# A change to a kernel

A Trainium2 kernel in raw Bass. Each change is traced through the code before it is run; then its result is given, and at the end why.

## The inputs

From the reference program:

~~~python
D_MODEL = 1024
BATCH = 1
SEQ = 256
DEPTH = 2
N_A_LAYERS = DEPTH // 2
N_B_LAYERS = DEPTH - N_A_LAYERS
N_DENSE = (DEPTH + 1) // 2
N_MOE = DEPTH // 2
D_RNN = D_MODEL
N_LRU_BLOCKS = 8
LRU_BW = D_RNN // N_LRU_BLOCKS
CONV_W = 4
LRU_C = 8.0
N_HEADS = 16
HEAD_DIM = 64
D_ATTN = N_HEADS * HEAD_DIM
Q_BLOCK = 128
D_FF = 2816
N_EXPERTS = 8
TOP_K = 2
D_EXP = 3584
EPS = 1e-6
kernel_name = "yoco_rglru_fox_moe_hybrid"
_drawn_inputs = setup_inputs
def setup_inputs(seed: int = 0) -> dict:
    key = jax.random.key(seed)
    ks = jax.random.split(key, 24)
    f32 = jnp.float32
    def nrm(k, shape, fan_in):
        return jax.random.normal(k, shape, f32) * (fan_in ** -0.5)
    x = jax.random.normal(ks[0], (BATCH, SEQ, D_MODEL), f32)
    norm_g = 1.0 + 0.02 * jax.random.normal(ks[1], (DEPTH, 2, D_MODEL), f32)
    lru_w_in = nrm(ks[2], (N_A_LAYERS, D_MODEL, 2 * D_RNN), D_MODEL)
    lru_conv_w = nrm(ks[3], (N_A_LAYERS, CONV_W, D_RNN), CONV_W)
    lru_conv_b = 0.02 * jax.random.normal(ks[4], (N_A_LAYERS, D_RNN), f32)
    lru_gate_w = nrm(ks[5], (N_A_LAYERS, 2, N_LRU_BLOCKS, LRU_BW, LRU_BW), LRU_BW)
    lru_gate_b = 0.1 * jax.random.normal(ks[6], (N_A_LAYERS, 2, D_RNN), f32)
    u = jax.random.uniform(ks[7], (N_A_LAYERS, D_RNN), f32, minval=0.9, maxval=0.999)
    s = u ** (1.0 / LRU_C)
    lru_lambda = jnp.log(s) - jnp.log1p(-s)
    lru_w_out = nrm(ks[8], (N_A_LAYERS, D_RNN, D_MODEL), D_RNN)
    kv_norm_g = 1.0 + 0.02 * jax.random.normal(ks[9], (D_MODEL,), f32)
    w_kvf = nrm(ks[10], (D_MODEL, 2 * D_ATTN + N_HEADS), D_MODEL)
    b_f = 3.0 + 0.5 * jax.random.normal(ks[11], (N_HEADS,), f32)
    fox_w_qg = nrm(ks[12], (N_B_LAYERS, D_MODEL, 2 * D_ATTN), D_MODEL)
    fox_w_o = nrm(ks[13], (N_B_LAYERS, D_ATTN, D_MODEL), D_ATTN)
    mlp_w_gu = nrm(ks[14], (N_DENSE, D_MODEL, 2 * D_FF), D_MODEL)
    mlp_w_down = nrm(ks[15], (N_DENSE, D_FF, D_MODEL), D_FF)
    moe_router = nrm(ks[16], (N_MOE, D_MODEL, N_EXPERTS), D_MODEL)
    moe_w_gu = nrm(ks[17], (N_MOE, N_EXPERTS, D_MODEL, 2 * D_EXP), D_MODEL)
    moe_w_down = nrm(ks[18], (N_MOE, N_EXPERTS, D_EXP, D_MODEL), D_EXP)
    final_norm_g = 1.0 + 0.02 * jax.random.normal(ks[19], (D_MODEL,), f32)
    return {"x": x, "norm_g": norm_g, "lru_w_in": lru_w_in, "lru_conv_w": lru_conv_w,
            "lru_conv_b": lru_conv_b, "lru_gate_w": lru_gate_w, "lru_gate_b": lru_gate_b,
            "lru_lambda": lru_lambda, "lru_w_out": lru_w_out, "kv_norm_g": kv_norm_g,
            "w_kvf": w_kvf, "b_f": b_f, "fox_w_qg": fox_w_qg, "fox_w_o": fox_w_o,
            "mlp_w_gu": mlp_w_gu, "mlp_w_down": mlp_w_down, "moe_router": moe_router,
            "moe_w_gu": moe_w_gu, "moe_w_down": moe_w_down, "final_norm_g": final_norm_g}
def setup_inputs(seed=0):
    import zlib
    import numpy as np
    out = dict(_drawn_inputs(seed))
    spreads = {}
    factors = {'kv_norm_g': 3.728, 'final_norm_g': 2.83}
    for name, (base, spread) in spreads.items():
        noise = np.random.default_rng([zlib.crc32(name.encode()), seed]).standard_normal(out[name].shape)
        drawn = base * np.exp(spread * noise) if base else spread * noise
        out[name] = __import__('jax').numpy.asarray(drawn.astype(out[name].dtype))
    for name, factor in factors.items():
        out[name] = (out[name] * factor).astype(out[name].dtype)
    return out
~~~

## The kernel

This version passes the check below. Parts that the changes do not touch are left out, as marked.

~~~python
from contextlib import ExitStack
import concourse.bass as bass
from concourse import mybir
P = 128
D = 1024
T = 256
NT = T // P
KD = D // P
NHEADS = 16
HD = D // NHEADS
D_FF = 2816
D_EXP = 3584
NE = 8
EPS = 1e-6
# ... lines 15 to 21 left out
HALF = D // 2
# ... lines 23 to 28 left out
U_K, U_Q, U_G, U_O = U_V + 4, U_V + 8, U_V + 12, U_V + 16
U_MOE = U_O + 4
JU = 42
J6 = JU // RAW
NPAIR = 4
WIDE = 1024
G_AT, U_AT, D_AT = (0, 8, 20, 32), (4, 12, 24, 34), (16, 28, 36, 40)
GU_UNITS, D_UNITS = (4, 4, 4, 2), (4, 4, 4, 2)
# ... lines 37 to 45 left out
R_NORM, R_KVN, R_CB, R_CW, R_GB, R_LAM, R_END = 0, 32, 40, 48, 80, 96, 104
def yoco_kernel(nc, x_in, norm_g, lru_w_in, lru_conv_w, lru_conv_b, lru_gate_w, lru_gate_b, lru_lambda,
# ... lines 48 to 52 left out
    with ctx:
        def sb(name, shape, dt=f32, into=ctx):
            return into.enter_context(nc.sbuf_tensor(name, shape, dt))
        def sem(name):
            return ctx.enter_context(nc.semaphore(name))
# ... lines 58 to 60 left out
        act_hi = sb("act_hi", [P, KD, T], f32r)
        act_lo = sb("act_lo", [P, KD, T], f32r)
# ... lines 63 to 65 left out
        xs = sb("xs", [P, NT, D])
# ... lines 67 to 69 left out
        before = sb("before", [P, P])
# ... lines 71 to 81 left out
        ss = sb("ss", [P, 4, NT])
        msq = sb("msq", [P, 4, NT])
        rstd = sb("rstd", [P, 4, NT])
        neghalf = sb("neghalf", [P, NT])
# ... lines 86 to 90 left out
        pinv = sb("pinv", [P, PS, NT])
        route = sb("route", [P, 12, NT, NE])
        top8 = sb("top8", [P, NT, 8])
        rcol = sb("rcol", [P, 4, NT])
# ... lines 95 to 100 stand in the diff
        row_i = sb("row_i", [P, 2, NT], i32)
        prod = sb("prod", [P, 2, NT, NE])
        gate_t = sb("gate_t", [P, 2, NT])
        first_row = sb("first_row", [P, NT, NE])
        zeros = sb("zeros", [P, D])
# ... lines 106 to 108 left out
        gate_l = sb("gate_l", [P, NT])
# ... lines 110 to 118 left out
        th = xs[:, :, :].rearrange("p t d -> p (t d)").rearrange("p (c n) -> p c n", c=KD)
        with ExitStack() as att:
            k_T = sb("k_T", [P, KD, T], f32, att)
            q_T = sb("q_T", [P, KD, T], f32, att)
            v_sb = sb("v_sb", [P, NT, D], f32, att)
# ... lines 124 to 130 left out
        with ExitStack() as ffn:
# ... lines 132 to 135 left out
            tok = sb("tok", [P, D], f32, ffn)
            y_sb = sb("y_sb", [P, D], f32, ffn)
            sel = sb("sel", [P, NT, P], f32r, ffn)
            sel_f = sb("sel_f", [P, NT, P], f32, ffn)
            sel_T = sb("sel_T", [P, T], f32r, ffn)
            gfin_bc = sb("gfin_bc", [P, D], f32, ffn)
            gmoe_bc = sb("gmoe_bc", [P, D], f32, ffn)
            xs_g = sb("xs_g", [P, NT, D], f32, ffn)
# ... lines 144 to 151 stand in the diff
        y_rows = nc.dram_tensor("y_rows", (ROWS, D), f32, kind="Internal").ap()
        raw_full = [sem(f"raw_full{i}") for i in range(RAW)]
        hi_done, lo_done, unit_used = sem("hi_done"), sem("lo_done"), sem("unit_used")
        x0_loaded, x1_loaded, rows_loaded, bf_loaded, gatew_loaded = (sem(n) for n in ("x0_loaded", "x1_loaded", "rows_loaded", "bf_loaded", "gatew_loaded"))
        first_hi, first_lo, rstd0_ready, msq0_ready = sem("first_hi"), sem("first_lo"), sem("rstd0_ready"), sem("msq0_ready")
        smallw_loaded, gfin_loaded, stored = (sem(n) for n in ("smallw_loaded", "gfin_loaded", "stored"))
        blank, consts = sem("blank"), sem("consts")
        rows_T, cols_ready = sem("rows_T"), sem("cols_ready")
        small_hi, small_lo = sem("small_hi"), sem("small_lo")
        lam_abs, lam_exp = sem("lam_abs"), sem("lam_exp")
        sq_act, sq_dve, msq_ready, rstd_ready, xs_ready = (sem(n) for n in ("sq_act", "sq_dve", "msq_ready", "rstd_ready", "xs_ready"))
        ms_ready, rms_ready, xs_act_ready, w_part, d_part, hT_done = (sem(n) for n in ("ms_ready", "rms_ready", "xs_act_ready", "w_part", "d_part", "hT_done"))
        norm_T, act_hi_done, act_lo_done = sem("norm_T"), sem("act_hi_done"), sem("act_lo_done")
        link_v = sem("link_v")
        tap_ready, xc_ready, gates_done, half_ready = (sem(n) for n in ("tap_ready", "xc_ready", "gates_done", "half_ready"))
        sig_done, loga_ready, decay_done, bx_done, sqrt_done, gelu_done = (sem(n) for n in ("sig_done", "loga_ready", "decay_done", "bx_done", "sqrt_done", "gelu_done"))
        yl_ready, alt_hi_done, alt_lo_done, x_added = (sem(n) for n in ("yl_ready", "alt_hi_done", "alt_lo_done", "x_added"))
        silu_done, h_done, hid_hi_done, hid_lo_done = (sem(n) for n in ("silu_done", "h_done", "hid_hi_done", "hid_lo_done"))
        f_done, f_abs, f_exp, c_blank, c_ready, c_hi_done, c_lo_done, c_sel_ready = (sem(n) for n in ("f_done", "f_abs", "f_exp", "c_blank", "c_ready", "c_hi_done", "c_lo_done", "c_sel_ready"))
        k_ready, v_ready, q_ready, tg_ready = (sem(n) for n in ("k_ready", "v_ready", "q_ready", "tg_ready"))
        s_done, s_ready, p_exp, p_norm, pt_done, pt_ready, pv_done, o_ready, g_done = (sem(n) for n in ("s_done", "s_ready", "p_exp", "p_norm", "pt_done", "pt_ready", "pv_done", "o_ready", "g_done"))
        logits_done, o_part, v1_ready, e_ready, mask_ready, rank_done, njobs_ready = (sem(n) for n in ("logits_done", "o_part", "v1_ready", "e_ready", "mask_ready", "rank_done", "njobs_ready"))
        xs_hi_done, src_ready = sem("xs_hi_done"), sem("src_ready")
        sq3_act, sq3_dve, rstd3_ready, xT_done, xT_copied, xg_ready = (sem(n) for n in ("sq3_act", "sq3_dve", "rstd3_ready", "xT_done", "xT_copied", "xg_ready"))
        sel_built, gathered, tok_hi_done, tok_lo_done = (sem(n) for n in ("sel_built", "gathered", "tok_hi_done", "tok_lo_done"))
        zeros_ready, tok_blank, y_blank, gmoe_loaded, xsg_ready, rows_ready, tok_sent = (sem(n) for n in ("zeros_ready", "tok_blank", "y_blank", "gmoe_loaded", "xsg_ready", "rows_ready", "tok_sent"))
        tok_loaded, tok_T, y_free, y_stored, y_most_stored, moe_added = (sem(n) for n in ("tok_loaded", "tok_T", "y_free", "y_stored", "y_most_stored", "moe_added"))
# ... lines 179 to 185 stand in the diff
            return w.rearrange("(k p) n -> p k n", p=P)[:, 4 * k_half:4 * k_half + 4, HALF * col_half:HALF * col_half + HALF]
        w_in, w_out, w_gu, w_dn = lru_w_in[0], lru_w_out[0], mlp_w_gu[0], mlp_w_down[0]
        w_qg, w_o = fox_w_qg[0], fox_w_o[0]
        dn_v = w_dn.rearrange("(k p) n -> p k n", p=P)
# ... lines 190 to 195 left out
        def moe_slot(g):
            s = (U_MOE % SPL, (U_MOE + 1) % SPL, (U_MOE + 2) % SPL, SPL)[g % MSPL]
            if s < SPL:
                return w_hi[:, s, :], w_lo[:, s, :]
            return alt_hi[:].rearrange("p c n -> p (c n)"), alt_lo[:].rearrange("p c n -> p (c n)")
        block = ctx.enter_context(nc.Block())
        @block.sync
        def _(sp):
            def load(u, n, width, src):
                if not (isinstance(n, int) and u + RAW * n < RAW):
                    sp.wait_ge(lo_done, units(u, n) - RAW + 1)
                dst = raw[:, u % RAW, :].rearrange("p (k n) -> p k n", n=width)
                sp.dma_start(dst, src).then_inc(raw_full[u % RAW], 16)
            sp.dma_start(x[:, 0, :], x_in[0, 0:P, :]).then_inc(x0_loaded, 16)
            sp.dma_start(x[:, 1, :], x_in[0, P:2 * P, :]).then_inc(x1_loaded, 16)
            for c in range(8):
                load(U_XB + c, 0, 256, cols256(w_in, c))
                if c == 3:
                    sp.dma_start(gate_w[:, :, :], lru_gate_w[0].rearrange("g n d e -> d (g n) e")).then_inc(gatew_loaded, 16)
# ... lines 215 to 218 left out
            with sp.Fori(0, (PAIRS - 1) // 2) as i:
                for m in range(2):
# ... lines 221 to 223 left out
                    load(u + 2, i, D, dn_v[:, bass.ds(4 * i + 2 * m, 2), :])
            load(U_V - 1, 0, D, dn_v[:, 2 * PAIRS - 2:2 * PAIRS, :])
            for c in range(4):
                load(U_V + c, 0, HALF, square(w_kvf[:, D:2 * D], c // 2, c % 2))
# ... lines 228 to 231 left out
            for c in range(4):
                load(U_O + c, 0, HALF, square(w_o, c % 2, c // 2))
            def expert_unit(e, k):
                for p in range(NPAIR):
                    n = GU_UNITS[p]
                    for at, part in ((G_AT[p], 0), (U_AT[p], D_EXP)):
                        if at <= k < at + n:
                            kt, width = (2, WIDE) if n == 4 else (4, 512)
                            lo = part + WIDE * p
                            return e_gu[e][:, kt * (k - at):kt * (k - at) + kt, lo:lo + width], width
                    if D_AT[p] <= k < D_AT[p] + D_UNITS[p]:
                        return e_dn[e][:, 4 * p + k - D_AT[p]:4 * p + k - D_AT[p] + 1, :], UW
            def expert(j, e, first, last):
                for k in range(first, last):
                    src, width = expert_unit(e, k)
                    load(U_MOE + k, J6 * j, width, src)
            with sp.Fori(0, NE) as j:
                expert(j, j, 0, JU)
            sp.wait_ge(njobs_ready, 1)
            pair = sp.value_load(last_pair[0:1, 0:1], min_val=NE // 2 - 1, max_val=NE - 1)
            with sp.If(pair > NE // 2 - 1):
# ... lines 253 to 261 stand in the diff
            g.memset(ident[:], 0.0).then_inc(blank, 1)
            g.memset(ones[:], 1.0).then_inc(blank, 1)
            g.memset(mask2[:], 0.0).then_inc(blank, 1)
            g.memset(neghalf[:], -0.5).then_inc(blank, 1)
            g.iota(iota[:], [[1, P]], base=0, channel_multiplier=0,
# ... lines 267 to 276 left out
            def inverse_rms(n):
                for t in range(NT):
                    pool.wait_ge(ms_ready, 2 * (n - 1) + t + 1)
                    g.tensor_tensor(rstd[:, n, t:t + 1], msq[:, n, t:t + 1], neghalf[:, 0:1], ALU.pow).then_inc(rms_ready, 1)
            g.memset(zeros[:], 0.0).then_inc(zeros_ready, 1)
            for t, (squared, ready) in enumerate(((sq_act, rstd0_ready), (sq_dve, rstd_ready))):
                pool.wait_ge(squared, 1)
                g.tensor_scalar(msq[:, 0, t:t + 1], ss[:, 0, t:t + 1], 1.0 / D, EPS, ALU.mult, ALU.add).then_inc(msq0_ready, 1)
                pool.wait_ge(msq0_ready, t + 1)
                g.tensor_tensor(rstd[:, 0, t:t + 1], msq[:, 0, t:t + 1], neghalf[:, 0:1], ALU.pow).then_inc(ready, 1)
            pool.dma_start(wf_raw[:], w_kvf.rearrange("(k p) n -> p k n", p=P)[:, :, 2 * D:]).then_inc(smallw_loaded, 16)
# ... lines 288 to 291 left out
            pool.wait_ge(unit_used, U_FF + 5)
# ... lines 293 to 295 left out
            pool.wait_ge(unit_used, U_K + 1)
# ... lines 297 to 300 left out
            pool.dma_start(gfin_bc[:], final_norm_g.partition_broadcast(P)).then_inc(gfin_loaded, 16)
            pool.wait_ge(gmoe_loaded, 16)
            for half in range(2):
                w = slice(HALF * half, HALF * half + HALF)
                for t in range(NT):
                    pool.wait_ge(x_added, 9 + 2 * half + t)
                    if half:
                        pool.wait_ge(sq3_dve, t + 1)
                        g.tensor_tensor(rstd3[:, t:t + 1], ms3[:, 1, t:t + 1], neghalf[:, 0:1], ALU.pow).then_inc(rstd3_ready, 1)
# ... lines 310 to 320 left out
            pair = pool.value_load(last_pair[0:1, 0:1], min_val=NE // 2 - 1, max_val=NE - 1)
            pool.wait_ge(y_stored, 32 * pair + 17)
            g.tensor_tensor(zeros[:, 0:2], neghalf[:], neghalf[:], ALU.add).then_inc(y_most_stored, 1)
            pool.wait_ge(y_most_stored, 1)
            for t in range(NT):
# ... lines 326 to 336 stand in the diff
            def split_hi(u, n=0):
                act.wait_ge(raw_full[u % RAW], raw_count(u, n))
                if not (isinstance(n, int) and u + RAW * n < SPL):
                    act.wait_ge(unit_used, units(u, n) - SPL + 1)
                a.activation(w_hi[:, u % SPL, :], raw[:, u % RAW, :], ACT.Copy).then_inc(hi_done, 1)
            def squares(n):
                a.activation(xs[:, 0, :], x[:, 0, :], ACT.Square, accum_out=ss[:, n, 0:1]).then_inc(sq_act, 1)
            def norm_hi(gain, hi):
                for c in range(KD):
                    if c % 2 == 0:
                        act.wait_ge(norm_T, c // 2 + 1)
                    a.activation(hi[:, c, :], bank[c // 2][:, (c % 2) * T:(c % 2 + 1) * T], ACT.Copy,
                                 scale=cols[:, gain + c:gain + c + 1]).then_inc(act_hi_done, 1)
            def block_hi(n, t, gain, hi):
                for c in range(KD):
                    if c % 2 == 0:
                        act.wait_ge(norm_T, 4 + 8 * (n - 1) + 4 * t + c // 2 + 1)
                    lo = (c % 2) * T + t * P
                    a.activation(hi[:, c, t * P:(t + 1) * P], bank[4 + c // 2][:, lo:lo + P], ACT.Copy,
                                 scale=cols[:, gain + c:gain + c + 1]).then_inc(act_hi_done, 1)
            def scale_half(n):
                act.wait_ge(rms_ready, 2 * n)
                a.activation(xs[:, 1, HALF:], x[:, 1, HALF:], ACT.Copy, scale=rstd[:, n, 1:2]).then_inc(xs_act_ready, 1)
# ... lines 360 to 375 left out
            a.activation(lam_s[:, 1, :], lam_s[:, 0, :], ACT.Exp, scale=-1.0).then_inc(lam_exp, 1)
            def last_tap(u):
                act.wait_ge(unit_used, u + 1)
# ... lines 379 to 383 left out
            def gate_tanhs(j):
                act.wait_ge(half_ready, 1)
                for c in (2 * j, 2 * j + 1):
# ... lines 387 to 389 left out
                    a.activation(th[:, c, :], bank[c % 4][:, 0:T], ACT.Tanh, scale=0.5, bias=half_gb[:, c:c + 1]).then_inc(sig_done, 1)
                    a.activation(i_sb[:, j % 2, c % 2, :], bank[c % 4][:, T:2 * T], ACT.Tanh, scale=0.5,
                                 bias=half_gb[:, KD + c:KD + c + 1]).then_inc(sig_done, 1)
            def decays(h):
                part = slice(4 * h, 4 * h + 4)
                act.wait_ge(loga_ready, h + 1)
                a.activation(decay[:, part, :], th[:, part, :], ACT.Exp, scale=-2.0).then_inc(decay_done, 1)
                act.wait_ge(decay_done, 2 * h + 1)
                a.activation(th[:, part, :], th[:, part, :], ACT.Tanh).then_inc(decay_done, 1)
            def half_sqrt(h):
                part = slice(4 * h, 4 * h + 4)
                act.wait_ge(decay_done, 2 * h + 2)
                a.activation(th[:, part, :], th[:, part, :], ACT.Sqrt, scale=0.25).then_inc(sqrt_done, 1)
            def gelu_unit(c):
                act.wait_ge(unit_used, U_GB + c + 1)
# ... lines 405 to 447 left out
            def ff_silu(u_gate, n, p, m):
                act.wait_ge(unit_used, units(u_gate, n) + 1)
# ... lines 450 to 454 left out
            act.wait_ge(unit_used, U_FF + 1)
# ... lines 456 to 460 left out
            with act.Fori(0, (PAIRS - 1) // 2) as i:
                for m in (1, 2):
# ... lines 463 to 467 left out
                    act.wait_ge(unit_used, units(u, i))
# ... lines 469 to 475 left out
            for k in range(1, 13):
                if k == 2:
                    act.wait_ge(act_lo_done, 5 * KD)
                    for c in range(KD):
                        a.activation(act_hi[:, c, :], bank[4 + c // 2][:, (c % 2) * T:(c % 2 + 1) * T], ACT.Copy,
                                     scale=cols[:, R_NORM + 2 * KD + c:R_NORM + 2 * KD + c + 1]).then_inc(act_hi_done, 1)
                if k == 5:
                    act.wait_ge(f_abs, 1)
                    a.activation(f_s[:, 2, :], f_s[:, 1, :], ACT.Exp, scale=-1.0).then_inc(f_exp, 1)
                if k == 9:
                    act.wait_ge(c_ready, 1)
                    act.wait_ge(c_blank, 1)
                    for row in (0, 64):
                        a.activation(c_neg[row:row + NHEADS, :], f_s[:, 0, :], ACT.Copy, scale=-1.0).then_inc(c_hi_done, 1)
                if k in (2, 4):
                    half = (k - 2) // 2
                    act.wait_ge(unit_used, U_V + k)
                    for t in range(NT):
                        a.activation(v_sb[:, t, HALF * half:HALF * half + HALF], bank[2 * half + t][:], ACT.Copy).then_inc(v_ready, 1)
                if 5 <= k <= 8:
                    act.wait_ge(unit_used, U_V + k)
                    a.activation(k_T[:, 2 * (k - 5):2 * (k - 5) + 2, :], bank[4 + (k - 5) % 2][:].rearrange("p (c n) -> p c n", c=2),
                                 ACT.Copy).then_inc(k_ready, 1)
                if 9 <= k <= 12:
                    act.wait_ge(unit_used, U_V + k)
                    a.activation(q_T[:, 2 * (k - 9):2 * (k - 9) + 2, :], bank[4 + (k - 9) % 2][:].rearrange("p (c n) -> p c n", c=2),
                                 ACT.Copy, scale=HD ** -0.5).then_inc(q_ready, 1)
# ... lines 503 to 509 left out
            def exps(i):
                for e in range(2):
                    b = 2 * (i % 2) + e
                    act.wait_ge(s_ready, 2 * i + e + 1)
                    for t, cut in enumerate((slice(0, P), slice(P, 3 * P))):
                        a.activation(prob[:, b, cut], prob[:, b, cut], ACT.Exp, scale=-1.0, bias=negmax[:, b, t:t + 1],
                                     accum_out=psums[:, b, t:t + 1]).then_inc(p_exp, 1)
            def out_gate(i):
                if i % 2:
                    act.wait_ge(unit_used, U_G + i // 2 + 1)
                else:
                    act.wait_ge(g_done, i // 2 + 1)
                a.activation(tg[:, i, :], bank[6 + i % 2][:, 0:T], ACT.Tanh, scale=0.5).then_inc(tg_ready, 1)
            def heads_hi(i):
                act.wait_ge(o_ready, i + 1)
                a.activation(alt_hi[:, i, :], q_T[:, i, :], ACT.Copy, scale=0.5).then_inc(alt_hi_done, 1)
# ... lines 526 to 541 left out
            def square_half(t):
                act.wait_ge(x_added, 9 + t)
                a.activation(xs[:, t, 0:HALF], x[:, t, 0:HALF], ACT.Square, scale=1.0 / 32, accum_out=ms3[:, 0, t:t + 1]).then_inc(sq3_act, 1)
# ... lines 545 to 548 left out
            def source_hi(t):
                act.wait_ge(rstd3_ready, t + 1)
                a.activation(alt_hi[:].rearrange("p c n -> p (c n)")[:, t * D:(t + 1) * D], x[:, t, :], ACT.Copy,
                             scale=rstd3[:, t:t + 1]).then_inc(xs_hi_done, 1)
# ... lines 553 to 564 left out
            def tokens_hi():
                for c in range(KD):
                    if c % 2 == 0:
                        act.wait_ge(gathered, c // 2 + 1)
                    a.activation(act_hi[:, c // 2, (c % 2) * P:(c % 2 + 1) * P], bank[4 + c // 2][:, (c % 2) * P:(c % 2 + 1) * P],
                                 ACT.Copy, scale=cols[:, R_NORM + 3 * KD + c:R_NORM + 3 * KD + c + 1]).then_inc(tok_hi_done, 1)
            def moe_hi(i, g):
                u, n = U_MOE + g, 2 * J6 * i
                act.wait_ge(raw_full[u % RAW], raw_count(u, n))
                act.wait_ge(unit_used, units(u, n) - MSPL + 1)
                if g == MLEAD:
                    act.wait_ge(gathered, KD // 2)
                a.activation(moe_slot(g)[0], raw[:, u % RAW, :], ACT.Copy).then_inc(hi_done, 1)
            def silu_pair(j, p):
                act.wait_ge(unit_used, U_MOE + JU * j + U_AT[p])
                if p:
                    act.wait_ge(e_h, NPAIR * j + p)
                n = 256 * GU_UNITS[p]
                a.activation(silu[:, 0:n], banks2[0][:, 0:n], ACT.Silu).then_inc(e_silu, 1)
            def hid_hi_pair(j, p):
                act.wait_ge(e_T, NPAIR * j + p + 1)
                n = 256 * GU_UNITS[p]
                a.activation(hid3_hi if p == NPAIR - 1 else hid_hi_1[:, 0:n], banks2[3][:, 0:n], ACT.Copy).then_inc(e_hid_hi, 1)
            def expert_pair(i, final):
                a.activation(scrap[:], ident[:, 0:1], ACT.Silu)
                for b in range(2):
                    j = 2 * i + b
                    final_job = final and b == 1
                    for k in range(JU):
                        if k in U_AT:
                            silu_pair(j, U_AT.index(k))
                        if k == T_AT[NPAIR - 1]:
                            hid_hi_pair(j, NPAIR - 1)
                        if k == TOK_AFTER + 1 and not final_job:
                            act.wait_ge(tok_T, j + 1)
                            a.activation(act_hi[:, 0:4, :].rearrange("p c n -> p (c n)"), banks2[0][:], ACT.Copy).then_inc(tok_hi_done, 1)
                        if k == TOK_LOAD_AT and not final_job:
                            act.wait_ge(tok_sent, 4 * 16)
                            act.dma_start(tok[:], tok_rows[bass.ds(P * j + P, P), :]).then_inc(tok_loaded, 16)
                        if not (final_job and k + MLEAD >= JU):
# ... lines 605 to 615 stand in the diff
                        act.wait_ge(y_free, j + 2)
                        act.dma_start(y_rows[bass.ds(P * j, P), :], y_sb[:]).then_inc(y_stored, 16)
            split_hi(U_MOE + 2)
            tokens_hi()
            for t in range(NT):
                act.wait_ge(xg_ready, 3 + t)
                a.activation(xs_g[:, t, :], xs_g[:, t, :], ACT.Copy, scale=rstd3[:, t:t + 1]).then_inc(xsg_ready, 1)
            act.wait_ge(njobs_ready, 1)
            pair = act.value_load(last_pair[0:1, 0:1], min_val=NE // 2 - 1, max_val=NE - 1)
# ... lines 625 to 632 stand in the diff
            chain = [0]
            def link(ins):
                chain[0] += 1
                ins.then_inc(link_v, 1)
# ... lines 637 to 641 left out
            def squares(n):
                v.tensor_tensor_reduce(out=xs[:, 1, :], in0=x[:, 1, :], in1=x[:, 1, :], scale=1.0, scalar=0.0,
                                       op0=ALU.mult, op1=ALU.add, accum_out=ss[:, n, 1:2]).then_inc(sq_dve, 1)
            def norm_lo(before, gain, hi, lo, first_bank=0, chunks=range(KD)):
                for c in chunks:
                    if c % 2 == 0:
                        dve.wait_ge(act_hi_done, before + c + 2)
                    v.scalar_tensor_tensor(out=lo[:, c, :], in0=bank[first_bank + c // 2][:, (c % 2) * T:(c % 2 + 1) * T],
                                           scalar=cols[:, gain + c:gain + c + 1], in1=hi[:, c, :].bitcast(f32),
                                           op0=ALU.mult, op1=ALU.subtract).then_inc(act_lo_done, 1)
            def block_lo(n, t, gain, hi, lo, chunks=range(KD)):
                for c in chunks:
# ... lines 654 to 656 left out
                    v.scalar_tensor_tensor(out=lo[:, c, t * P:(t + 1) * P], in0=bank[4 + c // 2][:, at:at + P],
                                           scalar=cols[:, gain + c:gain + c + 1], in1=hi[:, c, t * P:(t + 1) * P].bitcast(f32),
                                           op0=ALU.mult, op1=ALU.subtract).then_inc(act_lo_done, 1)
            def mean_square(n, t, part, so_far, into, count_sem=None):
                ins = v.tensor_tensor_reduce(out=xs[:, t, part], in0=x[:, t, part], in1=x[:, t, part], scale=1.0 / D, scalar=so_far,
# ... lines 662 to 666 left out
            def block0_norm(n):
# ... lines 668 to 670 left out
                v.tensor_scalar(xs[:, 0, :], x[:, 0, :], rstd[:, n, 0:1], None, ALU.mult).then_inc(xs_ready, 1)
# ... lines 672 to 677 left out
            def block1_scale(n):
                dve.wait_ge(rms_ready, 2 * n)
                v.tensor_scalar(xs[:, 1, 0:HALF], x[:, 1, 0:HALF], rstd[:, n, 1:2], None, ALU.mult).then_inc(xs_ready, 1)
            def add_half(t, half):
                w = slice(HALF * half, HALF * half + HALF)
                v.tensor_tensor(x[:, t, w], x[:, t, w], bank[2 * half + t][:], ALU.add).then_inc(x_added, 1)
# ... lines 684 to 707 left out
            for t, ready in enumerate((rstd0_ready, rstd_ready)):
                dve.wait_ge(ready, 1)
                v.tensor_scalar(xs[:, t, :], x[:, t, :], rstd[:, 0, t:t + 1], None, ALU.mult).then_inc(xs_ready, 1)
# ... lines 711 to 739 left out
            def log_decay(h):
                part = slice(4 * h, 4 * h + 4)
                dve.wait_ge(sig_done, 8 * h + 8)
                v.scalar_tensor_tensor(out=th[:, part, :], in0=th[:, part, :], scalar=1.0,
                                       in1=m2ls[:, part].rearrange("p (c o) -> p c o", o=1).to_broadcast([P, 4, T]),
                                       op0=ALU.add, op1=ALU.mult).then_inc(loga_ready, 1)
            def gated_input(h):
                part = slice(4 * h, 4 * h + 4)
                v.scalar_tensor_tensor(out=xc[:, part, :], in0=i_sb[:].rearrange("p j c n -> p (j c) n"), scalar=1.0, in1=xc[:, part, :],
                                       op0=ALU.add, op1=ALU.mult).then_inc(bx_done, 1)
# ... lines 750 to 914 left out
            def gated_heads(i):
                dve.wait_ge(pv_done, i + 1)
                dve.wait_ge(tg_ready, i + 1)
                v.scalar_tensor_tensor(out=q_T[:, i, :], in0=tg[:, i, :], scalar=1.0, in1=bank[4 + i % 2][:, 0:T],
                                       op0=ALU.add, op1=ALU.mult).then_inc(o_ready, 1)
# ... lines 920 to 941 left out
            dve.wait_ge(unit_used, U_O + 3)
# ... lines 943 to 949 left out
            dve.wait_ge(unit_used, U_O + 4)
# ... lines 951 to 985 left out
            v.tensor_scalar(last_pair[:], njobs_f[:, 1:2], float(NE // 2 - 1), None, ALU.add).then_inc(njobs_ready, 1)
# ... lines 987 to 1006 left out
            def tokens_lo():
                for c in range(KD):
# ... lines 1009 to 1011 left out
                    v.scalar_tensor_tensor(out=act_lo[part], in0=bank[4 + c // 2][:, (c % 2) * P:(c % 2 + 1) * P],
                                           scalar=cols[:, R_NORM + 3 * KD + c:R_NORM + 3 * KD + c + 1],
                                           in1=act_hi[part].bitcast(f32), op0=ALU.mult, op1=ALU.subtract).then_inc(tok_lo_done, 1)
            def moe_lo(i, g):
                u, n = U_MOE + g, 2 * J6 * i
                dve.wait_ge(hi_done, units(u, n) + 1)
                hi, lo = moe_slot(g)
                v.tensor_tensor(lo, raw[:, u % RAW, :], hi.bitcast(f32), ALU.subtract).then_inc(lo_done, 1)
            def hid_pair(j, p):
                dve.wait_ge(e_silu, NPAIR * j + p + 1)
                dve.wait_ge(unit_used, U_MOE + JU * j + U_AT[p] + GU_UNITS[p])
                if p:
                    dve.wait_ge(e_T, NPAIR * j + p)
                n = 256 * GU_UNITS[p]
                v.tensor_tensor(hid[:, 0:n], silu[:, 0:n], banks2[1][:, 0:n], ALU.mult).then_inc(e_h, 1)
            def hid_lo_pair(j, p):
                dve.wait_ge(e_hid_hi, NPAIR * j + p + 1)
                n = 256 * GU_UNITS[p]
                hi, lo = (hid3_hi, hid3_lo) if p == NPAIR - 1 else (hid_hi_1[:, 0:n], hid_lo_1[:, 0:n])
                v.tensor_tensor(lo, banks2[3][:, 0:n], hi.bitcast(f32), ALU.subtract).then_inc(e_hid_lo, 1)
            def expert_pair(i, final):
                for b in range(2):
                    j = 2 * i + b
                    final_job = final and b == 1
                    for k in range(JU):
# ... lines 1037 to 1050 left out
                        if k == TOK_AFTER + 1 and not final_job:
                            dve.wait_ge(tok_hi_done, KD + j + 1)
                            v.tensor_tensor(act_lo[:, 0:4, :].rearrange("p c n -> p (c n)"), banks2[0][:],
                                            act_hi[:, 0:4, :].rearrange("p c n -> p (c n)").bitcast(f32), ALU.subtract).then_inc(tok_lo_done, 1)
                        if not (final_job and k + MLEAD >= JU):
                            moe_lo(i, JU * b + k + MLEAD)
                        if k in T_AT[:NPAIR - 1]:
                            hid_lo_pair(j, T_AT.index(k))
                        if final_job and k in ADD_AT:
# ... lines 1060 to 1062 left out
                            v.scalar_tensor_tensor(out=x[:, t, :], in0=(xs, xs_g)[c][:, t, :], scalar=gate_t[:, c, t:t + 1], in1=x[:, t, :],
                                                   op0=ALU.mult, op1=ALU.add).then_inc(moe_added, 1)
                            dve.wait_ge(moe_added, n + 1)
            def expert_gates():
                dve.wait_ge(e_ready, 2)
                link(v.tensor_tensor(both(GATE), both(EXP), both(MASK), ALU.mult))
                link(v.tensor_reduce(rcol[:, 3, :], both(GATE), AX.X, ALU.add))
# ... lines 1070 to 1073 left out
                link(v.tensor_reduce(row_f[:, 1, :, :], prod[:], AX.X, ALU.add))
# ... lines 1075 to 1077 left out
                link(v.tensor_tensor(gate_l[:].rearrange("p (t o) -> p t o", o=1), route[:, GATE, :, NE - 1:NE],
                                     rcol[:, 1, :].rearrange("p (t o) -> p t o", o=1), ALU.mult))
            tokens_lo()
            split_lo(U_MOE + 2)
            token_rows()
            pair = dve.value_load(last_pair[0:1, 0:1], min_val=NE // 2 - 1, max_val=NE - 1)
# ... lines 1084 to 1108 stand in the diff
            def mm3(dst, l_hi, l_lo, r_hi, r_lo, start, stop):
                t_.matmul(dst, l_lo, r_hi, start=start, stop=False)
                t_.matmul(dst, l_hi, r_lo, start=False, stop=False)
                return t_.matmul(dst, l_hi, r_hi, start=False, stop=stop)
            def unit_ready(u, n=0):
                pe.wait_ge(lo_done, units(u, n) + 1)
            def stationary_unit(u, n, a_hi, a_lo, dst, first_count=None, between=None):
                if u == 0:
                    pe.wait_ge(first_lo, 1)
                else:
                    unit_ready(u, n)
                for f in range(2):
                    if f and between:
                        between()
                    for k in range(KD):
                        if first_count is not None and f == 0:
                            pe.wait_ge(act_lo_done, first_count + k + 1)
                            if u == 0 and k == KD // 2:
                                unit_ready(u)
                        w = slice(k * 256 + f * P, k * 256 + f * P + P)
                        last = mm3(dst[:, f * T:(f + 1) * T], w_hi[:, u % SPL, w], w_lo[:, u % SPL, w],
                                   a_hi[:, k, :], a_lo[:, k, :], k == 0, k == KD - 1)
                last.then_inc(unit_used, 1)
            def moving_unit(u, a_hi, a_lo, k_half, dst, before_k=None):
                unit_ready(u)
# ... lines 1134 to 1141 left out
                last.then_inc(unit_used, 1)
            def moving_unit_by_t(u, a_hi, a_lo, k_half, dst, half_done, before_k=None, between=None):
                unit_ready(u)
                for t in range(NT):
# ... lines 1146 to 1154 left out
                    last.then_inc(unit_used if t else half_done, 1)
# ... lines 1156 to 1167 left out
            def keep_warm(n, b=7):
                for _ in range(n):
                    t_.matmul(bank[b][:, 0:T], ones[:, 0:P], ones[:], start=True, stop=True)
# ... lines 1171 to 1221 left out
            moving_part(U_OUT + 2, 1, alt_hi, alt_lo, 1, bank[1]).then_inc(unit_used, 1)
            pe.wait_ge(gelu_done, 4)
            moving_part(U_OUT + 3, 1, alt_hi, alt_lo, 1, bank[3], None, lambda: transpose_block(1, 0)).then_inc(unit_used, 1)
# ... lines 1225 to 1235 left out
            def ff_down(u, n, p, m, first, last_one):
# ... lines 1237 to 1245 left out
                last.then_inc(unit_used, 1)
            first_pair_part(U_FF, 0, bank[0])
            transpose_block(1, 1)
            first_pair_part(U_FF, 1, bank[1]).then_inc(unit_used, 1)
            first_pair_part(U_FF + 1, 0, bank[2])
            first_pair_part(U_FF + 1, 1, bank[3]).then_inc(unit_used, 1)
# ... lines 1252 to 1284 left out
            ff_down_part(U_V - 2, PAIRS - 2, 1, False).then_inc(unit_used, 1)
            pe.wait_ge(h_done, PAIRS)
            ff_down_part(U_V - 1, PAIRS - 1, 1, True, lambda: transpose_block(2, 0)).then_inc(unit_used, 1)
# ... lines 1288 to 1292 left out
            moving_part(U_V, 1, alt_hi, alt_lo, 0, bank[1], kv_ready(1)).then_inc(unit_used, 1)
            moving_part(U_V + 1, 1, alt_hi, alt_lo, 1, bank[1], kv_ready(1)).then_inc(unit_used, 1)
# ... lines 1295 to 1334 left out
            def gate_half(i):
# ... lines 1336 to 1344 left out
                last.then_inc(unit_used if f else g_done, 1)
# ... lines 1346 to 1367 left out
            def transpose_half(t, half):
# ... lines 1369 to 1373 left out
                for c in range(4):
                    lo = HALF * half + P * c
# ... lines 1376 to 1423 left out
            def expert_in(u, n, i, p, dst):
                unit_ready(u, n)
                hi, lo = moe_slot(u - U_MOE)
                kt = 2 if GU_UNITS[p] == 4 else 4
                width = 2048 // kt
                for k in range(kt):
                    kk = kt * i + k
                    s = (slice(None), kk // 2, slice((kk % 2) * P, (kk % 2 + 1) * P))
                    for half in range(width // 512):
                        w = slice(k * width + half * 512, k * width + half * 512 + 512)
                        last = mm3(dst[half], act_hi[s], act_lo[s], hi[:, w], lo[:, w], kk == 0, kk == KD - 1)
                last.then_inc(unit_used, 1)
            def expert_out(u, n, i, p):
                unit_ready(u, n)
                hi, lo = moe_slot(u - U_MOE)
                h_hi, h_lo = (hid3_hi, hid3_lo) if p == NPAIR - 1 else (hid_hi_1, hid_lo_1)
                for k in range(2):
                    h = slice((2 * i + k) * P, (2 * i + k + 1) * P)
                    for half in range(2):
                        w = slice(k * D + half * HALF, k * D + half * HALF + HALF)
# ... lines 1444 to 1449 stand in the diff
                    pe.wait_ge(e_hid_lo, NPAIR * j + p)
                hid_rows = hid[:].rearrange("p (i q r) -> p i r q", q=P, r=2)
                for n in range(2 * GU_UNITS[p]):
                    last = t_.transpose(banks2[3][:, n * P:(n + 1) * P], hid_rows[:, n // 2, n % 2, :], ident[:])
                last.then_inc(e_T, 1)
            def tokens_T(j):
                pe.wait_ge(tok_loaded, 16 * j + 16)
                pe.wait_ge(e_silu, NPAIR * j + NPAIR)
# ... lines 1458 to 1460 left out
            def expert_pair(i, final):
                n = 2 * J6 * i
                for b in range(2):
                    j = 2 * i + b
                    final_job = final and b == 1
                    for k in range(JU):
                        u = U_MOE + JU * b + k
                        if k < 4:
                            pe.wait_ge(tok_lo_done, j + 2 * k + 2)
                        if k == JU - 1 and not final_job:
# ... lines 1471 to 1473 left out
                        for p in range(NPAIR):
                            if k == G_AT[p] and p:
                                pe.wait_ge(e_silu, NPAIR * j + p)
                            if k == U_AT[p] and p:
                                pe.wait_ge(e_h, NPAIR * j + p)
                            if k == D_AT[p]:
                                pe.wait_ge(e_hid_lo, NPAIR * j + p + 1)
                                if p == 0:
                                    pe.wait_ge(y_free, j + 1)
                            if G_AT[p] <= k < G_AT[p] + GU_UNITS[p]:
# ... lines 1484 to 1491 stand in the diff
                            pe.wait_ge(sell_built, 1)
                            pe.wait_ge(e_silu, NPAIR * j + NPAIR)
                            for t in range(NT):
                                last = t_.transpose(bank[0][:, t * P:(t + 1) * P], sel_f[:, t, :], ident[:])
                            last.then_inc(sell_T, 1)
            gather()
            pe.wait_ge(njobs_ready, 1)
            pair = pe.value_load(last_pair[0:1, 0:1], min_val=NE // 2 - 1, max_val=NE - 1)
# ... lines 1500 to 1506 stand in the diff
                pe.wait_ge(selT_ready, 1)
                for t in range(NT):
# ... lines 1509 to 1514 stand in the diff
def kernel(**inputs):
    import numpy as _np
    import concourse.bacc as _bacc
    from concourse.bass_utils import run_bass_kernel_spmd as _run
# ... lines 1519 to 1524 left out
    out = nc.dram_tensor("out_0", (1, T, D), mybir.dt.float32, kind="ExternalOutput").ap()
# ... lines 1526 to 1528 left out
~~~

## The check

Each version is built for the chip and then run in the instruction-level simulator with its race detector on. The run must end, and the outputs must be finite and agree with the reference within bounds. A version can fail by a data race, a semaphore race, a deadlock, NaN or inf, wrong values, a read of memory that it has not written, or a refusal by the build. The simulator fills memory that was never written with NaN and refuses most reads of bytes that still belong to an earlier tile.

## Change 1, to the kernel above

~~~diff
--- before.py
+++ after.py
@@ -95,6 +95,7 @@
         top2 = sb("top2", [P, NT, 8])
         ms3 = sb("ms3", [P, 2, NT])
         rstd3 = sb("rstd3", [P, NT])
+        ms4 = sb("ms4", [P, 2, NT])
         slot0 = sb("slot0", [P, NT])
         pick = sb("pick", [P, 2, NT, NE])
         row_f = sb("row_f", [P, 4, 2, NT])
@@ -144,8 +145,8 @@
         banks2 = [ctx.enter_context(nc.psum_tensor(f"bank{2 * i}_{2 * i + 1}", [P, WIDE], f32)) for i in range(4)]
         hid3_hi = act_hi[:, 4:6, :].rearrange("p c n -> p (c n)")
         hid3_lo = act_lo[:, 4:6, :].rearrange("p c n -> p (c n)")
-        y_hi = act_hi[:, 4:8, :].rearrange("p c n -> p (c n)")
-        y_lo = act_lo[:, 4:8, :].rearrange("p c n -> p (c n)")
+        y_hi = act_hi[:, 0:4, :].rearrange("p c n -> p (c n)")
+        y_lo = act_lo[:, 0:4, :].rearrange("p c n -> p (c n)")
         hid_hi_1, hid_lo_1 = (h[:].rearrange("p b n -> p (b n)") for h in (hid_hi, hid_lo))
         bank = [banks2[i // 2][:, (i % 2) * 512:(i % 2 + 1) * 512] for i in range(8)]
         tok_rows = nc.dram_tensor("tok_rows", (ROWS, D), f32, kind="Internal").ap()
@@ -179,7 +180,7 @@
         sell_built, sell_T, selT_ready, yhi_done, ylo_done, scattered = (sem(n) for n in ("sell_built", "sell_T", "selT_ready", "yhi_done", "ylo_done", "scattered"))
         y_back = [[sem(f"y_back{t}{c}") for c in range(2)] for t in range(NT)]
         e_silu, e_h, e_T, e_hid_hi, e_hid_lo = (sem(n) for n in ("e_silu", "e_h", "e_T", "e_hid_hi", "e_hid_lo"))
-        x_final, out_ready = sem("x_final"), sem("out_ready")
+        x_final, out_ready, y_half, sq4_act, sq4_dve, ms4_ready = (sem(n) for n in ("x_final", "out_ready", "y_half", "sq4_act", "sq4_dve", "ms4_ready"))
         def cols256(w, c):
             return w.rearrange("(k p) n -> p k n", p=P)[:, :, bass.ds(c * 256, 256)]
         def square(w, col_half, k_half):
@@ -253,9 +254,11 @@
                 with sp.Fori(NE, 2 * NE) as j:
                     expert(j, j - NE, 0, JU)
             for t in range(NT):
-                sp.wait_ge(out_ready, t + 1)
-                sp.dma_start(out[0, t * P:(t + 1) * P, :], xs[:, t, :]).then_inc(stored, 16)
-            sp.wait_ge(stored, NT * 16)
+                for half in range(2):
+                    w = slice(HALF * half, HALF * half + HALF)
+                    sp.wait_ge(out_ready, 2 * t + half + 1)
+                    sp.dma_start(out[0, t * P:(t + 1) * P, w], xs[:, t, w]).then_inc(stored, 16)
+            sp.wait_ge(stored, 2 * NT * 16)
         @block.gpsimd
         def _(pool):
             g = nc.gpsimd
@@ -326,11 +329,15 @@
                 for c, into in enumerate((xs, xs_g)):
                     g.indirect_dma_start(out=into[:, t, :], out_offset=None, in_=y_rows[:, :],
                                          in_offset=bass.IndirectOffsetOnAxis(ap=row_i[:, c, t:t + 1], axis=0)).then_inc(y_back[t][c], 16)
-            pool.wait_ge(sq_act, 2)
-            pool.wait_ge(sq_dve, 2)
-            g.tensor_scalar(msq[:, 3, :], ss[:, 3, :], 1.0 / D, EPS, ALU.mult, ALU.add).then_inc(msq_ready, 1)
-            pool.wait_ge(msq_ready, 1)
-            g.tensor_tensor(rstd[:, 3, :], msq[:, 3, :], neghalf[:], ALU.pow).then_inc(rstd_ready, 1)
+            pool.wait_ge(sq4_act, 2)
+            g.tensor_scalar(ms4[:, 0, :], ms4[:, 0, :], EPS, None, ALU.add).then_inc(ms4_ready, 1)
+            pool.wait_ge(ms4_ready, 1)
+            pool.wait_ge(sq4_act, 3)
+            g.tensor_tensor(ms4[:, 1, 0:1], ms4[:, 0, 0:1], ms4[:, 1, 0:1], ALU.add).then_inc(ms4_ready, 1)
+            pool.wait_ge(ms4_ready, 2)
+            g.tensor_tensor(rstd[:, 3, 0:1], ms4[:, 1, 0:1], neghalf[:, 0:1], ALU.pow).then_inc(rstd_ready, 1)
+            pool.wait_ge(sq4_dve, 1)
+            g.tensor_tensor(rstd[:, 3, 1:2], ms4[:, 1, 1:2], neghalf[:, 0:1], ALU.pow).then_inc(rstd_ready, 1)
         @block.scalar
         def _(act):
             a = nc.scalar
@@ -605,11 +612,12 @@
                             moe_hi(i, JU * b + k + MLEAD)
                         if k in T_AT[:NPAIR - 1]:
                             hid_hi_pair(j, T_AT.index(k))
-                    act.wait_ge(unit_used, U_MOE + JU * j + JU)
                     if final_job:
                         for half in range(2):
+                            act.wait_ge(unit_used if half else y_half, U_MOE + JU * j + JU if half else 1)
                             a.activation(y_hi[:, HALF * half:HALF * half + HALF], bank[4 + half], ACT.Copy).then_inc(yhi_done, 1)
                     else:
+                        act.wait_ge(unit_used, U_MOE + JU * j + JU)
                         act.wait_ge(y_stored, 16 * j + 1)
                         act.wait_ge(y_blank, 16 * (ROWS // P))
                         a.activation(y_sb[:], banks2[2][:], ACT.Copy).then_inc(y_free, 1)
@@ -625,8 +633,10 @@
             with act.Fori(0, pair) as i:
                 expert_pair(i, False)
             expert_pair(pair, True)
-            act.wait_ge(x_final, 1)
-            squares(3)
+            for n, (t, half) in enumerate(((0, 0), (1, 0), (0, 1))):
+                w = slice(HALF * half, HALF * half + HALF)
+                act.wait_ge(x_final, n + 1)
+                a.activation(xs[:, t, w], x[:, t, w], ACT.Square, scale=1.0 / 32, accum_out=ms4[:, half, t:t + 1]).then_inc(sq4_act, 1)
         @block.vector
         def _(dve):
             v = nc.vector
@@ -1084,25 +1094,34 @@
             with dve.Fori(0, pair) as i:
                 expert_pair(i, False)
             expert_pair(pair, True)
-            for half in range(2):
+            def last_y_lo(half):
                 w = slice(HALF * half, HALF * half + HALF)
                 dve.wait_ge(yhi_done, half + 1)
                 v.tensor_tensor(y_lo[:, w], bank[4 + half], y_hi[:, w].bitcast(f32), ALU.subtract).then_inc(ylo_done, 1)
-            for half in range(2):
-                for t in range(NT):
+            def add_last(t, half):
+                w = slice(HALF * half, HALF * half + HALF)
+                dve.wait_ge(scattered, 2 * half + t + 1)
+                v.scalar_tensor_tensor(out=x[:, t, w], in0=bank[2 * t + half], scalar=gate_l[:, t:t + 1], in1=x[:, t, w],
+                                       op0=ALU.mult, op1=ALU.add).then_inc(x_final, 1)
+            last_y_lo(0)
+            add_last(0, 0)
+            last_y_lo(1)
+            add_last(1, 0)
+            add_last(0, 1)
+            add_last(1, 1)
+            dve.wait_ge(x_final, 4)
+            dve.wait_ge(ms4_ready, 1)
+            v.tensor_tensor_reduce(out=xs[:, 1, HALF:], in0=x[:, 1, HALF:], in1=x[:, 1, HALF:], scale=1.0 / D, scalar=ms4[:, 0, 1:2],
+                                   op0=ALU.mult, op1=ALU.add, accum_out=ms4[:, 1, 1:2]).then_inc(sq4_dve, 1)
+            dve.wait_ge(gfin_loaded, 16)
+            dve.wait_ge(sq4_act, 3)
+            dve.wait_ge(sq4_dve, 1)
+            for t in range(NT):
+                dve.wait_ge(rstd_ready, 2 + t)
+                for half in range(2):
                     w = slice(HALF * half, HALF * half + HALF)
-                    dve.wait_ge(scattered, 2 * half + t + 1)
-                    last = v.scalar_tensor_tensor(out=x[:, t, w], in0=bank[2 * t + half], scalar=gate_l[:, t:t + 1], in1=x[:, t, w],
-                                                  op0=ALU.mult, op1=ALU.add)
-                    if half:
-                        last.then_inc(x_final, 1)
-            dve.wait_ge(x_final, 2)
-            squares(3)
-            dve.wait_ge(rstd_ready, 2)
-            dve.wait_ge(gfin_loaded, 16)
-            for t in range(NT):
-                v.scalar_tensor_tensor(out=xs[:, t, :], in0=x[:, t, :], scalar=rstd[:, 3, t:t + 1], in1=gfin_bc[:],
-                                       op0=ALU.mult, op1=ALU.mult).then_inc(out_ready, 1)
+                    v.scalar_tensor_tensor(out=xs[:, t, w], in0=x[:, t, w], scalar=rstd[:, 3, t:t + 1], in1=gfin_bc[:, w],
+                                           op0=ALU.mult, op1=ALU.mult).then_inc(out_ready, 1)
         @block.tensor
         def _(pe):
             t_ = nc.tensor
@@ -1444,6 +1463,19 @@
                         first, final = p == 0 and i == 0 and k == 0, p == NPAIR - 1 and i == 1 and k == 1
                         last = mm3(bank[4 + half], h_hi[:, h], h_lo[:, h], hi[:, w], lo[:, w], first, final)
                 last.then_inc(unit_used, 1)
+            def last_units(u, n):
+                for half in range(2):
+                    for i in range(2):
+                        unit_ready(u + i, n)
+                        hi, lo = moe_slot(u + i - U_MOE)
+                        for k in range(2):
+                            h = slice((2 * i + k) * P, (2 * i + k + 1) * P)
+                            w = slice(k * D + half * HALF, k * D + half * HALF + HALF)
+                            last = mm3(bank[4 + half], hid3_hi[:, h], hid3_lo[:, h], hi[:, w], lo[:, w], False, i == 1 and k == 1)
+                        if half:
+                            last.then_inc(unit_used, 1)
+                    if not half:
+                        last.then_inc(y_half, 1)
             def hidden_T(j, p):
                 pe.wait_ge(e_h, NPAIR * j + p + 1)
                 if p:
@@ -1484,8 +1516,10 @@
                                 expert_in(u, n, k - G_AT[p], p, (bank[0], bank[1]))
                             if U_AT[p] <= k < U_AT[p] + GU_UNITS[p]:
                                 expert_in(u, n, k - U_AT[p], p, (bank[2], bank[3]))
-                            if D_AT[p] <= k < D_AT[p] + D_UNITS[p]:
+                            if D_AT[p] <= k < D_AT[p] + D_UNITS[p] and not (final_job and p == NPAIR - 1):
                                 expert_out(u, n, k - D_AT[p], p)
+                        if final_job and k == D_AT[NPAIR - 1]:
+                            last_units(u, n)
                         if k == TOK_AFTER and not final_job:
                             tokens_T(j)
                         if k == TOK_AFTER and final_job:
@@ -1500,7 +1534,6 @@
             with pe.Fori(0, pair) as i:
                 expert_pair(i, False)
             expert_pair(pair, True)
-            keep_warm(6, 6)
             for half in range(2):
                 w = slice(HALF * half, HALF * half + HALF)
                 pe.wait_ge(ylo_done, half + 1)
@@ -1509,6 +1542,8 @@
                     dst = bank[2 * t + half]
                     t_.matmul(dst, sel_T[:, t * P:(t + 1) * P], y_lo[:, w], start=True, stop=False)
                     t_.matmul(dst, sel_T[:, t * P:(t + 1) * P], y_hi[:, w], start=False, stop=True).then_inc(scattered, 1)
+                if not half:
+                    keep_warm(1, 6)
 _INS = ["x", "norm_g", "lru_w_in", "lru_conv_w", "lru_conv_b", "lru_gate_w", "lru_gate_b", "lru_lambda", "lru_w_out",
         "kv_norm_g", "w_kvf", "b_f", "fox_w_qg", "fox_w_o", "mlp_w_gu", "mlp_w_down", "moe_router", "moe_w_gu",
         "moe_w_down", "final_norm_g"]
~~~

### Trace

1. Hunks in order.
 - `ms4` `[P, 2, NT]` is added, 16 bytes per partition.
 - `y_hi`/`y_lo` move from chunks 4:8 to 0:4 of `act_hi`/`act_lo`.
 - Semaphores `y_half, sq4_act, sq4_dve, ms4_ready` are added.
 - SP stores four half rows instead of two rows.
 - Pool computes the final rstd per token block from `ms4`.
 - ACT: the first half of the final copy waits on `y_half`, and three half squares replace `squares(3)`.
 - DVE: `last_y_lo`, `add_last`, one reduce into `ms4[:, 1, 1:2]`, then four output halves.
 - PE: `last_units` replaces `expert_out` for p = 3 of the final job. `keep_warm(6, 6)` becomes one warm matmul between the halves.

2. `last_units` against the old order. D_AT[3] = 40, D_UNITS[3] = 2. Old trips were k = 40 (i = 0) and k = 41 (i = 1), each over two inner k and both halves. The new code runs half 0 with i = 0, 1, then half 1 with i = 0, 1. Each bank gets the same four products with `h` slices 0:128 up to 384:512, inside hid3's 2 x 256 = 512 columns. Start is False throughout; bank 4 and bank 5 groups were opened at p = 0. Stop falls on i = 1, k = 1 for each bank. The old units are excluded by `not (final_job and p == NPAIR - 1)`, so nothing is added twice. The values hold.

3. Can `last_units` at k = 40 wait for a weight that needs unit 40 released? It waits `unit_ready(u + 1, n)`, unit 41. ACT's `moe_hi` for that unit waits `units(u, n) - MSPL + 1`. `moe_slot` cycles over four slots by `g % MSPL`, so with MSPL = 4 this asks for use only through unit 37, which precedes. SP's reuse waits are on `lo_done`, not on use. `moe_lo` follows hi. Slots of 40 and 41 are different. No cycle shows.

4. `unit_used` total: `if half: last.then_inc(unit_used, 1)` fires for i = 0 and 1, two increments, as before. ACT's second half waits `U_MOE + JU*j + JU`, exactly the final count. The conditional expression parses as that whole sum for half = 1, and 1 for half = 0 on `y_half`. `y_half` is incremented once, in the only final job.

5. Is `hid3` still being read while ACT writes `y_hi`? Half 0 writes chunks 0:2 (512 columns) while PE reads chunks 4:6 in half 1: disjoint bytes. At the old place they would overlap, so the move is what permits the early copy. Chunks 0:4 hold the tokens. Their last reader is `expert_in` at k = 34, 35, before unit 40 in PE order; the Trainium skill's TensorE page says matmuls complete in program order, so `y_half` covers them. The DVE token split that read `act_hi[0:4]` was awaited by PE through `tok_lo_done` (j + 8 at k = 3). The next token load into these chunks is guarded by `not final_job`. `y_lo` is written after `yhi_done`, hence after the same point.

6. PSUM banks. While PE writes bank 5 in half 1, ACT reads bank 4 (after `y_half`) and DVE reads bank 4 after `yhi_done` 1. ACT then reads bank 5 after the last unit, possibly beside DVE on bank 4: different banks. DVE takes bank 5 after `yhi_done` 2. Each bank has one engine at a time.

7. The scatter writes `bank[2 * t + half]`: half 0 banks 0 and 2, half 1 banks 1 and 3. `add_last(0, 0)` reads bank 0 on `scattered` 1, (1,0) bank 2 on 2, (0,1) bank 1 on 3, (1,1) bank 3 on 4; PE produces them in that order. Earlier users: SiLU of banks 0 and 1 is covered by PE's waits on `e_silu` NPAIR*j + 4. Banks 2 and 3 feed `hid_pair`, whose `e_h` the last `hidden_T` awaited. The selector transpose in bank 0 is behind `selT_ready`. The warm matmul writes bank 6; the last readers of banks 6 and 7 finished at `e_hid_lo` NPAIR*j + 4, awaited at k = 40. It goes into no result.

8. Does the interleave deadlock? DVE: y_lo(0), then add(0,0) needs `scattered` 1, which needs `ylo_done` 1, already given. Then y_lo(1) needs `yhi_done` 2, which needs PE's last unit, already issued before the scatter. PE half 1 waits `ylo_done` 2. Every edge points back in time.

9. Final statistics. ACT's squares run on `x_final` 1, 2, 3, for (0,0), (1,0), (0,1), the DVE order. Writes go to `ms4[:, 0, 0]`, `ms4[:, 0, 1]`, `ms4[:, 1, 0]`. Scale 1/32 squared is 1/1024 = 1/D. Pool waits `sq4_act` 2 before adding EPS to both first-half entries, waits `ms4_ready` 1 and `sq4_act` 3, adds, and waits 2 before the power. DVE reads `ms4[:, 0, 1:2]` after `ms4_ready` 1, so EPS is in exactly once for t = 1. It writes `ms4[:, 1, 1:2]`, and Pool reads it after `sq4_dve` 1. Both means come out as total/D + EPS, and no element is read unwritten.

10. Is a tensor column legal as the reduce's `scalar`? `mean_square` passes `scalar=so_far` to the same instruction; its callers lie in lines left out, but pointer scalars are an ordinary DVE operand. Pool's new operands are all SBUF, and `ALU.pow` on one column is already used there.

11. `rstd_ready` was 1 from the start (only t = 1 used it). Pool adds two, giving 2 then 3. DVE waits `2 + t`. Could the second power's increment meet the first wait? Each increment needs all eight cores, and each core takes the instructions in order, so the first completes first. Bytes `rstd[:, 3, 0]` and `[3, 1]` are separate.

12. `xs` as scratch. Earlier it held gathered rows read by the `moe_added` adds; each is followed by `dve.wait_ge(moe_added, n + 1)`, so `x_final` implies they finished. ACT writes three quarters, DVE the fourth. The outputs overwrite them after `sq4_act` 3 and `sq4_dve` 1. The reduce reads x after `x_final` 4, which also covers the output reads. SP waits `out_ready` 1, 2, 3, 4 in DVE's t-major order, and `stored` 64 equals four DMAs of 16.

13. Removed waits: Pool's `sq_act` 2, `sq_dve` 2 and `msq_ready` go together with their producers; `ss[:, 3]` and `msq[:, 3]` are no longer read at this end. `gfin_loaded` stays. Printed semaphores number roughly 140 with the four new ones, below the 256 on the core, of which some are reserved. The SBUF total cannot be formed, and `ms4` itself holds 16 bytes per partition.

14. Weighing. No fault was followed to its end. The riskiest access is ACT's early write of `y_hi` beside PE's second half; `y_hi = act_hi[:, 0:4, :]` with the `y_half` wait closes it. Residual doubt lies in the left-out DVE lines of the final job and in the reduce's scalar operand. The forecast is a pass.

Verdict before the run: it passes the check (chance of passing: 88 in 100).

### Result

The version passed the check. It also gave the right result on a Trainium2 chip.

## Why change 1 passed

A near version failed with a data race:

~~~text
RaceCondition: Single-core race (core 0)
WRITE(act_hi) without proper synchronization with prior op READ(act_hi) which is PE instruction #7188, but this WRITE is only synchronized with PE instructions through #7185.
Prior Instruction I-9713 :  PE Matmult out=[dt.float32@bank4_5_set+512:[[1024, 128], [1, 512]]] in=[dt.float32r@w_hi_set+2560:[[6144, 128], [1, 512]], dt.float32r@act_hi_set+1024:[[2048, 128], [1, 128]]] start_tensor_calc=False stop_tensor_calc=False tile_size=(128, 128) tile_position=(0, 0) 
[cut]
~~~

From that version to this one:

~~~diff
--- before.py
+++ after.py
@@ -146,6 +146,6 @@
         hid3_hi = act_hi[:, 4:6, :].rearrange("p c n -> p (c n)")
         hid3_lo = act_lo[:, 4:6, :].rearrange("p c n -> p (c n)")
-        y_hi = act_hi[:, 4:8, :].rearrange("p c n -> p (c n)")
-        y_lo = act_lo[:, 4:8, :].rearrange("p c n -> p (c n)")
+        y_hi = act_hi[:, 0:4, :].rearrange("p c n -> p (c n)")
+        y_lo = act_lo[:, 0:4, :].rearrange("p c n -> p (c n)")
         hid_hi_1, hid_lo_1 = (h[:].rearrange("p b n -> p (b n)") for h in (hid_hi, hid_lo))
         bank = [banks2[i // 2][:, (i % 2) * 512:(i % 2 + 1) * 512] for i in range(8)]
~~~

The weakest place is ACT's early copy of bank 4. It now waits only on `y_half`, which PE raises after half 0 of `last_units`. In half 1 PE still reads `hid3_hi`, that is `act_hi[:, 4:6, :]`.

The near version kept `y_hi = act_hi[:, 4:8, :]`, so its first 512 columns were exactly those chunks. The message fits. The PE read is at `act_hi_set+1024`, the start of chunk 4, and its output is `bank4_5_set+512`, bank 5. `w_hi_set+2560` is 2048 + 512, the half 1 columns at k = 0. The write was ordered only through #7185, and the read is #7188. The distance of three fits one `mm3`, whose third matmul pairs `l_hi` with `r_hi`, so #7185 is likely the last matmul of half 0.

`y_hi = act_hi[:, 0:4, :]` puts the write in the token chunks. Their last PE readers are the `expert_in` calls at k = 34 and 35. The Trainium skill's TensorE page says matmuls complete in program order, so `y_half` covers them.

Before change 1 the overlap at 4:8 was harmless, because `act.wait_ge(unit_used, U_MOE + JU * j + JU)` stood before both copies. The deciding rule comes from the code and the message: a semaphore covers only work up to its increment.

The trace in hindsight. The forecast was right. Step 5 decided it: it set the write of chunks 0:2 beside PE's half 1 read of chunks 4:6, and said of the old place "they would overlap", which is the near version's race. Step 3 assumed "with MSPL = 4", a value in left-out lines. Step 7 rested partly on the unseen producer of `selT_ready`, and step 10 on unseen callers of `mean_square`. The passing run settles for the checker that the build takes the reduce's tensor `scalar` and that no wait cycle exists; the chip run also gave the right result.

To carry over. When a wait at the end of a matmul group is replaced by one part way through it, list the operands that the remaining matmuls still read, and check that the early consumer's output, through every alias of the buffer, shares no bytes with them.
